# A change to a kernel

A Trainium2 kernel in raw Bass. Each change is traced through the code before it is run; then its result is given, and at the end why.

## The inputs

From the reference program:

~~~python
D_MODEL = 1024
BATCH = 1
SEQ = 512
DEPTH = 1
D_MIX = D_MODEL
D_LRU = D_MIX // 2
LRU_BLOCKS = 8
LRU_BLOCK = D_LRU // LRU_BLOCKS
CONV_WIDTH = 4
LRU_C = 8.0
N_HEADS = 8
N_KV_HEADS = 2
GQA_GROUP = N_HEADS // N_KV_HEADS
HEAD_DIM = (D_MIX - D_LRU) // N_HEADS
D_ATTN = N_HEADS * HEAD_DIM
WINDOW = 128
BLOCK_Q = 128
D_FF = 2816
RMS_EPS = 1e-6
D_IN = 2 * D_LRU + (N_HEADS + 2 * N_KV_HEADS) * HEAD_DIM
MASK_VALUE = -1e30
DEPTH_2 = 2
GRID_W = 64
CTX_LEN = 256
N_MIXERS = 4
D_FF_2 = -(-8 * D_MODEL // (3 * 256)) * 256
DEEPNORM_ALPHA = (2 * DEPTH_2) ** 0.25
DEEPNORM_BETA = (8 * DEPTH_2) ** -0.25
LN_EPS = 1e-5
ROPE_BASE = 10000.0
CHUNK = 64
NEG_INF = -1e30
RET_HEADS = 4
RET_DK = D_MODEL // RET_HEADS
RET_DV = 2 * RET_DK
NA_HEADS = 16
NA_DH = D_MODEL // NA_HEADS
NA_WIN_ROWS = 8
NA_WIN_COLS = 16
NA_QBLOCK_W = 16
NA_BAND_W = NA_QBLOCK_W + NA_WIN_COLS
MLA_HEADS = 16
MLA_NOPE = 64
MLA_ROPE = 32
MLA_V = 64
MLA_Q_LORA = 512
MLA_KV_LORA = 256
MLA_QBLOCK = 128
def setup_inputs(seed=0):
    out = dict(first_inputs(seed))
    for name, value in second_inputs(seed + 1).items():
        if name != "x":
            out[name + "_2"] = value
    return out
def setup_inputs(seed=0):
    import zlib
    import numpy as np
    out = dict(_drawn_inputs(seed))
    spreads = {}
    factors = {'b_rg': 23.322,
     'b_ig': 8.0,
     'ffn2_post_g': 3.373,
     'ada_b_2': 5.858,
     'ln_g_2': 2.856,
     'ln_b_2': 2.764,
     'na_rpb_2': 64.0}
    for name, (base, spread) in spreads.items():
        noise = np.random.default_rng([zlib.crc32(name.encode()), seed]).standard_normal(out[name].shape)
        drawn = base * np.exp(spread * noise) if base else spread * noise
        out[name] = __import__('jax').numpy.asarray(drawn.astype(out[name].dtype))
    for name, factor in factors.items():
        out[name] = (out[name] * factor).astype(out[name].dtype)
    return out
~~~

## The kernel

This version passes the check below. Parts that the changes do not touch are left out, as marked.

~~~python
import itertools
import math
import numpy as np
from collections import deque
from contextlib import ExitStack
import concourse.bass as bass
from concourse import mybir
ALU = mybir.AluOpType
ACT = mybir.ActivationFunctionType
F32 = mybir.dt.float32
F32R = mybir.dt.float32r
P = 128
L = 512
LC = 256
D = 1024
DC = D // P
# ... lines 17 to 24 left out
LN_EPS = 1e-5
# ... lines 26 to 29 left out
SUB2 = ((512, 256), (0, 256), (256, 256))
SUB3 = ((0, 256), (256, 256), (512, 256))
ACC = 12560
LAST_SQ = 6656
# ... lines 34 to 39 stand in the diff
HALF = 20
SUMS = ("T1", "T3", "T2")
PIECES = {384: [("m", 4096)] + [("m", 6656 + 384 * i) for i in (0, 1, 2, 3, 4, 11, 12, 13, 14)] + [
    ("hid", 3072), ("hid", 3456), ("hid", 7168), ("hid", 7552)] + [("m", 6656 + 384 * i) for i in (19, 20, 5, 6, 15, 16, 17, 18, 7, 8, 9, 10)],
# ... lines 44 to 55 left out
MQ, MK, MV, MS, MP, MO, MX = 0, 2048, 2560, 3072, 5120, 7168, 9216
# ... lines 57 to 67 left out
class Signal:
    def __init__(self, sem, step):
        self.sem, self.step, self.n, self.when = sem, step, 0, {}
    def of(self, *keys):
        self.n += self.step
        for k in keys:
            self.when[k] = self.n
        return self.sem, self.step
# ... lines 76 to 88 left out
        self.engine, self.board, self.order, self.passed = engine, board, order, {}
    def play(self, part, items):
        begun = {}
        for it, piece in self.order:
# ... lines 93 to 96 left out
    def wait_ge(self, name, key):
        if not self.board.real:
            return
        s = self.board[name]
        v = s.when[key]
        if self.passed.get(name, 0) < v:
            self.passed[name] = v
            self.engine.wait_ge(s.sem, v)
# ... lines 105 to 113 left out
class Mark:
    def __init__(self, name, plan):
        self.name, self.plan = name, plan
    def of(self, *keys):
        for k in keys:
            self.plan.made[self.name, k] = self.plan.ops[self.plan.engine][-1]
        return self, 0
class Op:
    def __init__(self, engine, item, piece, waits, takes, lasts, table):
        self.engine, self.item, self.piece, self.waits = engine, item, piece, waits
        self.takes, self.lasts, self.table = takes, lasts, table
        self.then, self.due, self.at, self.done = [], LATE, 0.0, False
class Sketch:
    def __init__(self, plan):
        self.plan = plan
    def __getattr__(self, name):
        def take(*a, **k):
            if name != "then_inc":
                self.plan.note(name, k["out"] if "out" in k else a[0], a, k)
# ... lines 133 to 139 stand in the diff
    def __missing__(self, name):
        self[name] = Mark(name, self)
        return self[name]
    def wait_ge(self, name, key):
        own = self.made.get((name, key))
        self.waits.append(own if own and own.engine == self.engine else (name, key))
    def play(self, part, items):
        for it in items:
# ... lines 148 to 151 left out
    def note(self, name, out, a, k):
        n = math.prod(out.shape[1:])
        table = None
        if self.engine == "tensor":
            if name == "transpose" or n == P and a[1].dtype == F32 and a[1].shape[0] == P:
                takes = 109
            elif a[1].dtype == F32R:
# ... lines 159 to 185 left out
        it, piece = self.here
# ... lines 187 to 193 left out
        it = op.item
# ... lines 195 to 199 left out
    def arrange(self):
# ... lines 201 to 220 left out
        turn, left, ready = [], {}, []
# ... lines 222 to 226 left out
        after = {id(a): b for some in self.ops.values() for a, b in zip(some, some[1:])}
        ready = [op for op in every if not left[id(op)]]
# ... lines 229 to 254 left out
        return op.done or op in block or op.engine not in (block[0].engine, "tensor", "sync") and all(self.coming(x, block) for x in op.takes_of)
# ... lines 256 to 259 left out
    def run(self, families):
        heads = {engine: [] for engine in self.ops}
        doing, order = {engine: [] for engine in self.ops}, {engine: [] for engine in self.ops}
        free, table, landed = dict.fromkeys(self.ops, 0.0), None, 0.0
        events, n = [0.0], itertools.count()
        for (engine, _), queue in families.items():
# ... lines 266 to 314 left out
def schedule(known=()):
    items, weights = [], []
    owner, turn, chains = {}, {}, {}
# ... lines 318 to 321 left out
    state = {"coming": 0, "pair": None, "hid_free": [], "misc_free": [], "h_free": [], "acc_free": [], "held": None, "begin": True}
    bank6 = (0, 1, 2, 3, 4, 5)
    def put(kind, **kw):
        items.append(Work(kind=kind, id=len(items), **kw))
        return items[-1]
    def bank(some=bank6):
        i = turn.get(some, 0)
        turn[some] = i + 1
        return some[i % len(some)]
    def from_bank(i):
        turn[bank6] = i
    def seat(b, signal, key):
        before = owner.get(b, [])
        owner[b] = [(signal, key)]
        return before
    def tmp(which, n):
        w = 1 if n <= 256 else 2
        i = -(-ra[which] // w) * w % 4
        ra[which] = i + w
        keys = [(which, i + k) for k in range(w)]
        while any(k in it["keys"] for it in adds for k in keys):
            put("sum", **adds.pop(0))
        return (0 if which == "a" else 1024) + i * 256, [e for k in keys for e in slots.get(k, [])], keys
    def free(keys, *events):
        for k in keys:
            slots[k] = list(events)
    def step(s):
        wait = next(chains[s][1], None)
# ... lines 350 to 426 left out
    def ready(j):
# ... lines 428 to 440 left out
        elif slot in closing:
# ... lines 442 to 528 left out
        for (_, _, nk, src, ((base, emptier, post),)), j in zip(specs, held):
# ... lines 530 to 541 left out
    def rows_by_group(srcs, ver, after, key, dest, order=(4, 5, 0, 1, 2, 3), pairs=False, banks=(), early=0, low_dest=None):
# ... lines 543 to 545 left out
        for i in range(0, 6, size):
            groups = []
            for tt in order[i:i + size]:
                force_tokens(tt * P, P)
                b = banks.pop(0) if banks else bank()
                groups.append(put("group", tt=tt, bank=b, po=0, before=seat(b, "drain_dve" if low_dest else "drain_act", len(items))))
# ... lines 552 to 570 left out
    def sum_add(inst, s, c, tile, ready, square, after=(), late=False):
        it = dict(inst=inst, s=s, c=c, tile=tile, ready=ready, square=square, after=list(after), off=0, keys=[])
        if c < 2 if square else 2 <= c < 4:
            it["after"] += acc_read.get(s, [])
        if square:
            if c >= 2:
                it["off"], it["after"], it["keys"] = tmp("a", 256)
                free(it["keys"], ("acc", (inst, s, c)))
            put("square", **it)
            if c >= 2:
                adds.append(it)
                while len(adds) > (1 if late and c < DC - 1 else 0):
                    put("sum", **adds.pop(0))
        else:
            put("sum", **it)
        if c == DC - 1:
# ... lines 587 to 594 stand in the diff
        i = turn["chain"] = turn.get("chain", 0) + 1
        return (6, 7)[i % 2]
    def root(inst, s, eps, b, before):
        i = turn["root"] = turn.get("root", 0) + 1
        put("root_sum", inst=inst, s=s, eps=eps, bank=b, before=before, col=i % 4 * 2)
        acc_read[s] = [("ps", ("root", inst, s))]
        yield 2.4
        off, after, keys = tmp("b", 256)
        free(keys, ("ps", ("rs", inst, s)))
        put("root_diag", inst=inst, s=s, off=off, after=after, col=i % 4 * 2)
        if inst == "f1p" and s == 0:
            chains[1][0] = 0
            step(1)
        yield 1.2
        put("root_row", inst=inst, s=s, off=off, bank=b)
    def before_norm(inst, s, after):
        for c in range(DC):
            sum_add(inst, s, c, "x", ready_x.pop((inst, c, s)), True)
# ... lines 613 to 623 left out
    def mod_send(c, s, ready, after):
        off, free_before, keys = tmp("a", 256)
        put("mod_send", ver=4, c=c, s=s, ready=ready, after=after, off=off, slot=free_before)
        free(keys, ("h_lo", (4, c, s)))
# ... lines 628 to 633 left out
    def norm_chain(s, inst, post, f_key, x_ready, send):
        b = chain_bank()
        yield from root(inst, s, RMS_EPS, b, seat(b, "f_scaled", (inst, 7, s)))
        for j in range(DC + 3):
# ... lines 638 to 640 left out
                put("norm_add", inst=inst, j=j - 1, s=s, x=x_ready(j - 1, s))
            if j >= 3:
                send(j - 3, s)
# ... lines 644 to 665 stand in the diff
            if c >= 2:
                send(c - 2, s)
            if c < DC + 1:
                yield 0.8
        if out:
            chains[s + 10] = [0.5, later("ln_out", inst=inst, ln=ln, s=s)]
    def after_ln(inst, ver, ln, layer, g):
        def send(c, s):
            who = s // 2
            idx = [k for k, v in enumerate(BEHIND) if v == (layer, who, ln, g)][0]
            uoff, after, ukeys = tmp("a", 256)
            put("ln_send", inst=inst, ver=ver, ln=ln, layer=layer, who=who, g=g, idx=idx, c=c, s=s,
                uoff=uoff, slot=after, after=state["h_free"])
            free(ukeys, ("h_lo", (ver, c, s)))
# ... lines 680 to 694 left out
    def ffn(f, gu, dn, parts, segs, subs, ends, ver, down, scaled, between=None, first=6, whole=1, steps=together, begun=None, per=48, ahead=None, halves=None):
# ... lines 696 to 700 left out
        done, summed_up = itertools.count(), False
# ... lines 702 to 705 left out
        for pi, size in enumerate(parts):
# ... lines 707 to 718 left out
            def up_post(k, pi=pi, over_hid=over_hid):
                def post(g):
                    off, after, keys = tmp("b", g.n)
# ... lines 722 to 807 left out
    def seven_products(f, ver, gu, blocks, n, gates, over_hid, pitch, turned):
        for pi, k, c in (blocks,):
# ... lines 810 to 814 left out
            def product(name, q, x, before):
                j = ops[q]
                ready(j)
                g = put("seven", w=j, slot=where[j], lo=low[j], name=name, f=f, ver=ver, x=x, n=n, bank=banks[name],
                        first=name in ("P1", "P2", "P5"), before=before)
# ... lines 820 to 822 left out
            def snap(name):
                off, after, keys = wide(n, "a")
# ... lines 825 to 830 left out
            def add(name, copied, off, g, out, after=()):
                put("seven_add", key=(*key, name), off=off, g=ids[g], bank=banks[g], n=n, out=out, after=list(after), snap=(*key, copied))
            def up(half, gate, source):
                off, after, keys = wide(n, "b")
# ... lines 835 to 891 left out
    def first_mixer():
# ... lines 893 to 907 left out
        def v_turn(h, b):
# ... lines 909 to 935 left out
        def root_sums(inst, s, b, ks, root=True):
# ... lines 937 to 941 left out
        def root_diag(inst, s, col):
            off, after, keys = tmp("a", 256)
# ... lines 944 to 952 left out
        first = by_steps([projection(8 + c, ("q", c), MQ + c * 512, 0.125) for c in range(4)] +
# ... lines 954 to 1102 left out
    def retention():
# ... lines 1104 to 1109 left out
        keys = {512: (4, 5), 0: (0, 1, 2, 3, 4, 5)}
# ... lines 1111 to 1120 left out
        def queries_keys(h):
            first = {}
# ... lines 1123 to 1199 left out
        ov.update(oc=pro, p=[pro, pro, pro], st=pro, sg={0: pro, 512: pro})
# ... lines 1201 to 1225 left out
    def neighbourhood():
# ... lines 1227 to 1242 left out
        for half in range(2):
# ... lines 1244 to 1264 left out
            def keys(pair):
# ... lines 1266 to 1352 left out
        free([(ab, i) for ab in "ab" for i in range(4)], ("na_ps", ("t", 1, 15, 1)))
# ... lines 1354 to 1398 left out
    def store(c, s):
# ... lines 1400 to 1410 left out
    for it in items:
        if it.kind in ("ada", "load") or it.kind == "prep" and not it.q:
# ... lines 1413 to 1429 left out
class Tiles:
# ... lines 1431 to 1435 left out
        self.TMP, self.PAR, self.CON = sb("tmp", [P, 2840], F32), sb("par", [P, NPAR], F32), sb("con", [P, 386], F32)
        self.MOD, self.ST, self.PS = sb("mod", [P, 264], F32), sb("st", [P, 8], F32), ps("ps", [P, 8, 512], F32)
        self.ident, self.one1024, self.one512 = self.CON[:, 0:128], self.CON[:, 128:256], self.CON[:, 256:384]
# ... lines 1439 to 1441 left out
    def x(self, c, t0, n, inst=""):
        return self.M[:, c * 512 + t0:c * 512 + t0 + n] if inst[:3] in ("l10", "l11") or inst[:3] == "l01" and t0 < 512 else self.X[:, c * 768 + t0:c * 768 + t0 + n]
# ... lines 1444 to 1509 left out
    def tmp(self, o, n):
        return self.TMP[:, o:o + n]
    def rs(self, t0, n):
        return self.TMP[:, 2048 + t0:2048 + t0 + n]
    def sm(self, o, n):
        return self.TMP[:, 2816 + o:2816 + o + n]
    def ps(self, it):
        return self.PS[:, it.bank, it.po:it.po + it.n]
    def root_columns(self, b):
        return self.PS[:, b, 0:256].rearrange("p (i c) -> p i c", c=P)[:, :, 0]
    def root_row(self, b):
        return self.PS[:, b, 256:512]
    def acc(self, s, c):
        part = (c + 1) % 2
        return self.M[:, ACC + s * 512 + part * 256:ACC + s * 512 + (part + 1) * 256]
    def last_square(self, c):
        return self.M[:, LAST_SQ + c * 256:LAST_SQ + (c + 1) * 256]
# ... lines 1527 to 1654 left out
        elif it.kind in ("prep", "ada", "load"):
# ... lines 1656 to 1702 left out
def tensor_program(e, w, S, m, items):
    def products(out, whi, wlo, xhi, xlo, first, last, shared=False):
# ... lines 1705 to 1707 left out
    def wait_all(events):
        for ev in events:
            w.wait_ge(*ev)
# ... lines 1711 to 1749 left out
    def seven(it):
        out = m.PS[:, it.bank, 0:it.n]
        for k in range(4):
            if k:
                yield
            if it.x[0] == "T":
                w.wait_ge("t_lo", (it.f, it.x, k))
# ... lines 1757 to 1764 left out
    def step(it):
        k = it.k
        xhi, xlo = moving(it, k)
        for g in it.groups:
# ... lines 1769 to 1771 left out
            done = products(m.ps(g), m.weight(0, g.slot, k * P, P), m.weight(1, g.slot, k * P, P), xhi, xlo,
                            it.first and not g.po, it.last, True)
            if it.last and g.ends:
                done.then_inc(*S["ps"].of(*g.ends))
    def rows(it):
# ... lines 1777 to 1785 left out
            if k == 7:
                done.then_inc(*S["ps"].of(g.id))
        if it.last and k % 2 == 1 and k < 7:
# ... lines 1789 to 1823 stand in the diff
            done = e.matmul(m.PS[:, it.bank, i * P:(i + 1) * P], m.acc(it.s, 7)[:, i * P:(i + 1) * P], m.one1024,
                            start=True, stop=True, skip_group_check=True)
        done.then_inc(*S["ps"].of(("root", it.inst, it.s)))
    def root_row(it):
        w.wait_ge("root_dve", ("diag", it.inst, it.s))
        for i in range(2):
            done = e.matmul(m.root_row(it.bank)[:, i * P:(i + 1) * P], m.one1024, m.tmp(it.off + i * P, P), start=True, stop=True,
                            skip_group_check=True)
        done.then_inc(*S["ps"].of(("rs", it.inst, it.s)))
    def lru_gate(it):
# ... lines 1834 to 1838 left out
    def v_turn(it):
# ... lines 1840 to 1844 left out
    def att_scores(it):
# ... lines 1846 to 1859 left out
    def att_turn(it):
        s = m.att_w(it.i, it.KT * P)
        for kt in range(it.KT):
# ... lines 1863 to 1866 left out
            done.then_inc(*S["att_ps"].of(("turn", it.i, kt)))
    def att_out(it):
        pp = slice(it.kv * 64, it.kv * 64 + 64)
        w.wait_ge("drain_act", ("v_turn", it.n // 2))
# ... lines 1871 to 1877 left out
    def mix_root(it):
# ... lines 1879 to 1910 left out
    def ret_finish(it):
# ... lines 1912 to 1928 left out
    def na_turn(it):
# ... lines 1930 to 1936 left out
    def na_attend(it):
# ... lines 1938 to 1940 left out
        for kt in range(4):
# ... lines 1942 to 1946 left out
            for hd in range(2):
                v = NVV + t * 512 + (it.c * 2 + hd) * 64
                done = e.matmul(m.PS[hd * 64:hd * 64 + 64, 4 + hd, it.b * P:(it.b + 1) * P], m.at(v, 64),
                                m.na_t(it.to[hd])[:, kt // 2, kt % 2 * P:(kt % 2 + 1) * P], start=kt == 0, stop=kt == 3,
                                skip_group_check=True)
        done.then_inc(*S["na_ps"].of(("o", it.half, it.p)))
# ... lines 1953 to 1959 stand in the diff
    def wait_all(events):
        for ev in events:
            w.wait_ge(*ev)
    def cond(it):
        w.wait_ge("d_cond", it.turn)
        e.activation(m.M[:, COND:COND + 2048], m.M[:, COND:COND + 2048], ACT.Silu).then_inc(*S["cond"].of(it.turn))
    def setup(it):
        e.activation(m.MOD[:, 232:264], m.par("ln_b", 0, 32), ACT.Identity, scale=ALPHA).then_inc(*S["setup_act"].of("lnb"))
    def prep(it):
# ... lines 1969 to 1977 left out
        if it.q[:1] == "S":
            w.wait_ge("wadd", (it.pid, it.q))
# ... lines 1980 to 1984 left out
    def snap(it):
        w.wait_ge("ps", it.g)
        wait_all(it.after)
        e.copy(m.tmp(it.off, it.n), m.PS[:, it.bank, 0:it.n]).then_inc(*S["snap"].of(it.key))
# ... lines 1989 to 1992 left out
    def seven_lo(it):
        key, t = it.key[:3], m.tmp(it.off, it.n)
        w.wait_ge("drain_dve", (*key, "up", it.key[3]))
        wait_all(it.over)
        for out, src in m.token_parts(it, 0, t):
            done = e.copy(out, src)
        done.then_inc(*S["hid_hi"].of((*key, "half", it.key[3])))
    def t_hi(it):
        for i, t in enumerate(SUMS):
            if i:
                yield
            w.wait_ge("t_full", (it.f, t, it.c))
            wait_all(it.after)
            e.copy(m.turned(t, 0, it.c, it.n), m.full(t, it.c, it.n)).then_inc(*S["t_hi"].of((it.f, t, it.c)))
    def t4_hi(it):
        w.wait_ge("t_full", (it.f, "T4", it.c))
        wait_all(it.after)
        e.copy(m.turned("T4", 0, it.c, it.n), m.full("T4", it.c, it.n)).then_inc(*S["t_hi"].of((it.f, "T4", it.c)))
    def square(it):
        src = m.f(it.c, it.s * 256, 256) if it.tile == "f" else m.x(it.c, it.s * 256, 256, it.inst)
# ... lines 2013 to 2021 stand in the diff
    def root_sum(it):
        w.wait_ge("ps", ("root", it.inst, it.s))
# ... lines 2024 to 2029 stand in the diff
        e.activation(m.h(0, it.c, it.s * 256, 256), m.x(it.c, it.s * 256, 256), ACT.Identity, scale=m.par(it.gain, it.c)).then_inc(
            *S["h_hi"].of((it.ver, it.c, it.s)))
    def mod_send(it):
        who, x = it.s // 2, m.x(it.c, it.s * 256, 256)
        scale, bias = m.mod(0, who, 1, it.c), m.mod(0, who, 0, it.c)
        wait_all(it.ready)
        w.wait_ge("mod", (0, "last"))
        wait_all(it.slot)
        e.activation(m.tmp(it.off, 256), x, ACT.Identity, scale=scale, bias=bias).then_inc(*S["h_full"].of((4, it.c, it.s)))
# ... lines 2039 to 2045 left out
    def ln_send(it):
        t = m.x(it.c, it.s * 256, 256, it.inst)
        scale, bias = m.mod(it.layer, it.who, it.g + 1, it.c), m.behind(it.idx, it.c)
        w.wait_ge("ln_t", (it.inst, it.c, it.s))
        w.wait_ge("mod", (it.layer, "last"))
        wait_all(it.slot)
        e.activation(m.tmp(it.uoff, 256), t, ACT.Identity, scale=scale, bias=bias).then_inc(*S["h_full"].of((it.ver, it.c, it.s)))
# ... lines 2053 to 2055 left out
    def ln_out(it):
# ... lines 2057 to 2059 left out
        e.activation(x, x, ACT.Identity, scale=ALPHA, bias=m.alpha_b(it.ln, it.c)).then_inc(*S["x_out"].of((it.inst, it.c, it.s)))
    def store(it):
        x = m.x(it.c, it.s * 256, 256, "l11")
        w.wait_ge("ln_t", ("l11", it.c, it.s))
        e.activation(x, x, ACT.Identity, bias=m.par("ln_b", 24 + it.c)).then_inc(*S["x_out"].of(("l11", it.c, it.s)))
# ... lines 2065 to 2073 left out
    def up(it):
        w.wait_ge("drain_dve", it.g)
        wait_all(it.over)
        e.copy(m.hid(0, it.k, it.pitch, it.t0, it.n), m.tmp(it.off, it.n)).then_inc(*S["hid_hi"].of(it.los[0]))
# ... lines 2078 to 2094 left out
    def lru_gate(it):
# ... lines 2096 to 2119 left out
    def v_turn(it):
        w.wait_ge("att_ps", ("v", it.h))
        e.copy(m.at(MV + it.h * 256, 256), m.PS[:, it.bank, 0:256]).then_inc(*S["drain_act"].of(("v_turn", it.h)))
    def att_scores(it):
# ... lines 2124 to 2135 left out
    def att_turn(it):
# ... lines 2137 to 2142 left out
    def att_sq(it):
        w.wait_ge("drain_dve", ("att_o", it.n, 1))
        w.wait_ge("att_ps", ("s", 7))
        sq = m.mix_sq(4, it.n * P, L).rearrange("p (g t) -> p g t", g=4)
        e.activation(sq, m.att_o(it.n), ACT.Square).then_inc(*S["att_act"].of(("sq", it.n)))
    def lru_sq(it):
# ... lines 2149 to 2151 left out
    def root_sqrt(it):
# ... lines 2153 to 2199 left out
    def ret_copy(it):
# ... lines 2201 to 2206 left out
        for c in range(4):
# ... lines 2208 to 2210 left out
            e.activation(m.tmp(it.offs[c], it.n), m.ret_o(c, it.t0, it.n), ACT.Square).then_inc(*S["ret_act"].of(("sq", it.h, it.t0, c)))
    def ret_finish(it):
# ... lines 2213 to 2215 left out
        e.activation(m.rs(t0, n), m.PS[:, it.bank, 0:n], ACT.Sqrt, bias=m.eps[RMS_EPS]).then_inc(*S["drain_act"].of(("ret_rs", h, t0)))
# ... lines 2217 to 2231 left out
    def na_turn(it):
# ... lines 2233 to 2245 left out
            if hd:
                yield
            e.copy(m.hid(0, k, 512, 0, L)[pp, :], m.PS[pp, 4 + hd, :]).then_inc(*S["na_act"].of(("y", k, hd)))
# ... lines 2249 to 2255 stand in the diff
            "na_turn": na_turn, "na_y": na_y, "snap": snap, "seven_silu": seven_silu, "seven_lo": seven_lo, "t_hi": t_hi, "t4_hi": t4_hi}
    w.wait_ge("d_par", 0)
    w.play(part, items)
def vector_program(e, w, S, m, items):
    def wait_all(events):
        for ev in events:
            w.wait_ge(*ev)
# ... lines 2263 to 2266 left out
    def prep_lo(it):
        j = it.j
        if j in HALVED:
            for half in range(2):
# ... lines 2271 to 2274 left out
                e.tensor_tensor(m.WLO[:, it.slot, some], m.RAW[:, j, some], m.WHI[:, it.slot, some], ALU.subtract).then_inc(
                    *S["lo_dve"].of((j, half), j))
        elif it.lo == "lo_dve":
            n = 512 if it.q else math.prod(it.shape)
            if it.q[:1] == "S":
                w.wait_ge("wadd", (it.pid, it.q))
# ... lines 2281 to 2283 left out
            e.tensor_tensor(m.block(1, it.slot, n), m.raw(it), m.block(0, it.slot, n), ALU.subtract).then_inc(*S["lo_dve"].of(j))
    def wadd(it):
# ... lines 2286 to 2292 left out
        elif it.q == "S1":
            w.wait_ge("wadd", (it.pid, "S3"))
            done = e.tensor_tensor(q21, q21, q22, ALU.add)
        elif it.q == "S2":
            w.wait_ge("wadd", (it.pid, "S3"))
            wait_all(it.taken)
            done = e.tensor_tensor(s2, q22, q11, ALU.subtract)
        else:
            w.wait_ge("wadd", (it.pid, "S2"))
# ... lines 2302 to 2305 left out
    def seven_add(it):
# ... lines 2307 to 2312 left out
    def seven_up(it):
# ... lines 2314 to 2325 left out
    def seven_lo(it):
        key, t = it.key[:3], m.tmp(it.off, it.n)
        w.wait_ge("hid_hi", (*key, "half", it.key[3]))
        for (out, src), (hi, _) in zip(m.token_parts(it, 1, t), m.token_parts(it, 0, t)):
            done = e.tensor_tensor(out, src, hi, ALU.subtract)
        done.then_inc(*S["hid_lo"].of((*key, "half", it.key[3]), *it.los))
    def t_full(it):
# ... lines 2333 to 2338 left out
    def t4_full(it):
# ... lines 2340 to 2344 left out
        e.tensor_tensor(full, m.h(0, it.c + 4, 0, n), m.h(1, it.c + 4, 0, n), ALU.add).then_inc(*S["t_sum"].of((it.f, "T4", it.c)))
        for part in range(2):
            w.wait_ge("t_lo", (it.f, "T2", it.c))
            w.wait_ge("t_sum", (it.f, "T4", it.c) if part == 0 else (it.f, "T4 hi", it.c))
            done = e.tensor_tensor(full, full, m.turned("T2", part, it.c, n), ALU.subtract)
            done.then_inc(*(S["t_full"].of((it.f, "T4", it.c)) if part else S["t_sum"].of((it.f, "T4 hi", it.c))))
    def t4_lo(it):
        w.wait_ge("t_hi", (it.f, "T4", it.c))
        wait_all(it.after)
        e.tensor_tensor(m.turned("T4", 1, it.c, it.n), m.full("T4", it.c, it.n), m.turned("T4", 0, it.c, it.n), ALU.subtract).then_inc(
            *S["t_lo"].of((it.f, "T4", it.c)))
    def t_add(it):
        f11, f12, f22 = (m.full(t, it.c, it.n) for t in SUMS)
        w.wait_ge("t_sum", (it.f, "T2", it.c))
        e.tensor_tensor(f11, f12, f11, ALU.subtract).then_inc(*S["t_full"].of((it.f, "T1", it.c)))
        w.wait_ge("t_full", (it.f, "T1", it.c))
        e.tensor_tensor(f12, f22, f12, ALU.subtract).then_inc(*S["t_full"].of((it.f, "T3", it.c)))
        w.wait_ge("t_full", (it.f, "T3", it.c))
        e.tensor_tensor(f22, f22, f11, ALU.subtract).then_inc(*S["t_full"].of((it.f, "T2", it.c)))
    def t_lo(it):
        for i, t in enumerate(SUMS):
# ... lines 2366 to 2368 left out
            if t == "T1":
                w.wait_ge("t_full", (it.f, "T2", it.c))
            e.tensor_tensor(m.turned(t, 1, it.c, it.n), m.full(t, it.c, it.n), m.turned(t, 0, it.c, it.n), ALU.subtract).then_inc(
                *S["t_lo"].of((it.f, t, it.c)))
    def sums(it):
        if it.c < 2:
            return
        acc, key = m.acc(it.s, it.c), (it.inst, it.s, it.c)
        old = acc
        if it.c >= 4:
            w.wait_ge("acc", (it.inst, it.s, it.c - 2))
        elif it.square:
# ... lines 2381 to 2384 left out
        if it.square:
            w.wait_ge("sq", key)
            src = m.tmp(it.off, 256)
        else:
            wait_all(it.ready)
            src = m.x(it.c, it.s * 256, 256, it.inst)
        e.tensor_tensor(acc, old, src, ALU.add).then_inc(*S["acc"].of(key))
    def sum_both(it):
        acc = m.acc(it.s, 7)
# ... lines 2394 to 2399 stand in the diff
        w.wait_ge("root_act", ("sqrt", it.inst, it.s))
        e.reciprocal(r, r).then_inc(*S["root_dve"].of(("recip", it.inst, it.s)))
        wait_all(it.after)
        w.wait_ge("root_dve", ("recip", it.inst, it.s))
        for i in range(2):
            done = e.tensor_scalar(m.tmp(it.off + i * P, P), m.ident, r[:, i:i + 1], scale, ALU.mult, ALU.mult)
        done.then_inc(*S["root_dve"].of(("diag", it.inst, it.s)))
    def rs_copy(it):
        w.wait_ge("ps", ("rs", it.inst, it.s))
        wait_all(it.after)
        e.tensor_copy(m.rs(it.s * 256, 256), m.root_row(it.bank)).then_inc(*S["rs"].of((it.inst, it.s)))
    def mean(it):
        w.wait_ge("ps", ("mean", it.inst, it.s))
        for c in range(DC):
# ... lines 2414 to 2417 left out
            e.tensor_tensor(x, x, m.PS[:, it.bank, 0:256], ALU.subtract).then_inc(*S["x_mid"].of((it.inst, c, it.s)))
    def rms_send(it):
        hi, lo = m.h(0, it.c, it.s * 256, 256), m.h(1, it.c, it.s * 256, 256)
        w.wait_ge("h_hi", (it.ver, it.c, it.s))
        e.scalar_tensor_tensor(out=lo, in0=m.x(it.c, it.s * 256, 256), scalar=m.par(it.gain, it.c), in1=hi,
                               op0=ALU.mult, op1=ALU.subtract).then_inc(*S["h_lo"].of((it.ver, it.c, it.s)))
    def mod_send(it):
        w.wait_ge("h_full", (4, it.c, it.s))
        w.wait_ge("h_hi", (4, it.c, it.s))
        e.tensor_tensor(m.h(1, it.c, it.s * 256, 256), m.tmp(it.off, 256), m.h(0, it.c, it.s * 256, 256), ALU.subtract).then_inc(
            *S["h_lo"].of((4, it.c, it.s)))
    def norm_apply(it):
        f = m.f(it.j, it.s * 256, 256)
        w.wait_ge(*it.f)
        w.wait_ge("ps", ("rs", it.inst, it.s))
        e.scalar_tensor_tensor(out=f, in0=f, scalar=m.par(it.post, it.j), in1=m.root_row(it.bank), op0=ALU.mult, op1=ALU.mult).then_inc(
            *S["f_scaled"].of((it.inst, it.j, it.s)))
    def norm_add(it):
        x = m.x(it.j, it.s * 256, 256)
        w.wait_ge("f_scaled", (it.inst, it.j, it.s))
        w.wait_ge(*it.x)
# ... lines 2439 to 2445 stand in the diff
    def ln_send(it):
        w.wait_ge("h_full", (it.ver, it.c, it.s))
        w.wait_ge("h_hi", (it.ver, it.c, it.s))
        e.tensor_tensor(m.h(1, it.c, it.s * 256, 256), m.tmp(it.uoff, 256), m.h(0, it.c, it.s * 256, 256), ALU.subtract).then_inc(
            *S["h_lo"].of((it.ver, it.c, it.s)))
    def ada(it):
        w.wait_ge("cond", it.turn)
        w.wait_ge(f"d_ring{it.raw % NR}", it.raw)
        for who in range(2):
# ... lines 2455 to 2458 left out
            e.tensor_tensor_reduce(m.at(ADA_OUT + who * 1024, 1024), m.RAW[:, it.raw % NR, :], m.cond(who), 1.0, 0.0, ALU.mult, ALU.add,
                                   m.mod(it.layer, who, 0, it.c)).then_inc(*S["ada"].of((it.layer, it.c, who)))
    def ada_add(it):
        layer = it.layer
        w.wait_ge("ada", (layer, 47, 1))
        for who in range(2):
            v = m.mod(layer, who, 0, 0, 48)
            e.tensor_tensor(v, v, m.par("ada_b", layer * 48, 48), ALU.add).then_inc(*S["mod"].of((layer, "add", who)))
            w.wait_ge("mod", (layer, "add", who))
            for g in (1, 4):
                v = m.mod(layer, who, g, 0, 8)
                e.tensor_scalar(v, v, 1.0, None, ALU.add).then_inc(*S["mod"].of((layer, "one", who), (layer, "last")))
            w.wait_ge("mod", (layer, "one", who))
            for idx, (lay, wh, ln, g) in enumerate(BEHIND):
                if (lay, wh) == (layer, who):
                    v = m.behind(idx, 0, 8)
                    e.tensor_tensor(v, m.par("ln_b", ln * 8, 8), m.mod(layer, who, g + 1, 0, 8), ALU.mult).then_inc(
                        *S["mod"].of((layer, "b", idx)))
                    w.wait_ge("mod", (layer, "b", idx))
                    e.tensor_tensor(v, v, m.mod(layer, who, g, 0, 8), ALU.add).then_inc(*S["mod"].of((layer, "last")))
    def gate(it):
        if it.scaled:
            s = m.at(GATE + it.slot * 512, it.n)
            w.wait_ge("ps", it.g)
            for h in halves(it.t0, it.n):
                w.wait_ge("rs", (it.f + "p", h))
            wait_all(it.after)
            e.tensor_tensor(s, m.ps(it), m.rs(it.t0, it.n), ALU.mult).then_inc(*S["drain_dve"].of(it.g))
# ... lines 2487 to 2494 left out
        out, ps = t, m.ps(it)
# ... lines 2496 to 2509 left out
        for key in it.f_before:
# ... lines 2511 to 2517 left out
        out, ps, old = x, m.ps(it), x
# ... lines 2519 to 2563 left out
    def scaled(it):
        dst, src, rs = m.at(it.dst, it.n), m.ps(it), m.rs(it.t0, it.n)
# ... lines 2566 to 2614 left out
    def att_scores(it):
# ... lines 2616 to 2644 left out
    def att_out(it):
# ... lines 2646 to 2650 left out
    def att_sum(it):
        sq = m.mix_sq(4, it.n * P, L)
# ... lines 2653 to 2656 left out
    def lru_sum(it):
        sq = m.mix_sq(0, 0, L)
# ... lines 2659 to 2750 left out
    def ret_finish(it):
# ... lines 2752 to 2756 left out
    def ret_recip(it):
        h, t0, rs = it.h, it.t0, m.rs(it.t0, it.n)
# ... lines 2759 to 2774 left out
    def na_q(it):
        w.wait_ge("na_hi", it.g)
        wait_all(it.after)
        e.scalar_tensor_tensor(out=m.na_q(1, it.c, 0, 512), in0=m.PS[:, it.bank, :], scalar=-0.125, in1=m.na_q(0, it.c, 0, 512),
                               op0=ALU.mult, op1=ALU.subtract).then_inc(*S["drain_dve"].of(it.g, ("na_q", it.half, it.c)))
    def na_k(it):
        w.wait_ge("na_hi", it.g)
        wait_all(it.after)
        e.tensor_tensor(m.na_k(1, it.c, it.t0, it.n), m.PS[:, it.bank, 0:it.n], m.na_k(0, it.c, it.t0, it.n), ALU.subtract).then_inc(
            *S["drain_dve"].of(it.g, ("na_k", it.half, it.c, it.t0)))
    def na_scores(it):
        for hd in range(2):
# ... lines 2787 to 2793 left out
            e.tensor_tensor_reduce(m.na_w(k).rearrange("p (a t) -> p a t", a=2), m.PS[:, hd, :].rearrange("p (a t) -> p a t", a=2),
                                   m.na_b(BKIND[it.b], hd), 1.0, 3.0e38, ALU.add, ALU.min, m.na_small(k, 0)).then_inc(
# ... lines 2796 to 2805 left out
    def na_y(it):
        k = it.half * 4 + it.c
        for hd in range(2):
# ... lines 2809 to 2812 left out
            e.tensor_tensor(m.hid(1, k, 512, 0, L)[pp, :], m.PS[pp, 4 + hd, :], m.hid(0, k, 512, 0, L)[pp, :], ALU.subtract).then_inc(
                *S["drain_dve"].of(("na_yh", it.half, it.c, hd), *([("na_y", it.half, it.c)] if hd else [])))
    def na_o(it):
# ... lines 2816 to 2818 left out
        e.scalar_tensor_tensor(out=x, in0=m.ps(it), scalar=m.mod(1, 0, 2, it.j), in1=x, op0=ALU.mult, op1=ALU.add).then_inc(
            *S["drain_dve"].of(it.g, ("l10", it.j, it.s)))
    part = {"setup": setup, "prep_lo": prep_lo, "sum": sums, "sum_both": sum_both, "root_diag": root_diag, "rs_copy": rs_copy, "mean": mean, "rms_send": rms_send,
            "mod_send": mod_send, "norm_apply": norm_apply, "norm_add": norm_add, "ln_apply": ln_apply, "ln_send": ln_send, "ada": ada, "ada_add": ada_add, "gate": gate, "up": up, "up_lo": up_lo,
            "down_f": down_f, "gated": gated, "mix_lambda": mix_lambda, "mix_pad": mix_pad, "scaled": scaled, "conv": conv, "rec_l": rec_l, "rec_c": rec_c,
            "rec_e": rec_e, "rec_g": rec_g, "att_scores": att_scores, "att_probs": att_probs, "att_out": att_out, "att_sum": att_sum, "lru_sum": lru_sum, "mix_apply": mix_apply, "mix_lo": mix_lo,
# ... lines 2825 to 2831 stand in the diff
    def wait_all(events):
        for ev in events:
            w.wait_ge(*ev)
    def prep_lo(it):
        j = it.j
        if it.lo == "lo_pool":
# ... lines 2838 to 2840 left out
            e.tensor_tensor(m.block(1, it.slot, n), m.raw(it), m.block(0, it.slot, n), ALU.subtract).then_inc(*S["lo_pool"].of(j))
    def gate(it):
        if it.scaled:
            s = m.at(GATE + it.slot * 512, it.n)
            w.wait_ge("silu", it.key)
            e.tensor_tensor(s, s, m.rs(it.t0, it.n), ALU.mult).then_inc(
                *S["gate_pool"].of(it.key, *((it.f, "rs", h) for h in halves(it.t0, it.n))))
    def ret_copy(it):
        w.wait_ge("ret_act", ("sq", it.h, it.t0, 3))
        a = m.tmp(it.offs[2], it.n)
        e.tensor_tensor(a, a, m.tmp(it.offs[3], it.n), ALU.add).then_inc(*S["ret_pool"].of(("sb", it.h, it.t0)))
# ... lines 2852 to 2854 left out
    def na_bias(it):
        w.wait_ge("d_misc", "mask2")
        for hd in range(2):
# ... lines 2858 to 2861 left out
            e.tensor_tensor(m.at(NBM + (it.y * 2 + hd) * 256, 256), m.at(NMSK + it.y * 256, 256), m.at(NSTRIP[it.at[hd]] + BOFF[it.y] * 8, 256),
                            ALU.subtract).then_inc(*S["bm"].of((it.half, it.c, it.y, hd)))
# ... lines 2864 to 2887 left out
        S = Board(lambda name: ctx.enter_context(nc.semaphore(name)))
# ... lines 2889 to 2999 left out
~~~

## The check

Each version is built for the chip and then run in the instruction-level simulator with its race detector on. The run must end, and the outputs must be finite and agree with the reference within bounds. A version can fail by a data race, a semaphore race, a deadlock, NaN or inf, wrong values, a read of memory that it has not written, or a refusal by the build. The simulator fills memory that was never written with NaN and refuses most reads of bytes that still belong to an earlier tile.

## Change 1, to the kernel above

~~~diff
--- before.py
+++ after.py
@@ -34,6 +34,7 @@
 GATE = 4608
 COND, ADA_OUT = 6656, 8704
 HALVED = (0, 1)
+SPARED = ()
 HEAD_ORDER = (0, 4, 1, 5, 2, 6, 3, 7)
 BEHIND = [(0, 0, 0, 3), (0, 1, 0, 3), (1, 0, 1, 0), (1, 1, 1, 0), (1, 0, 2, 3)]
 QUADS = ("A11", "S1", "S2", "S4", "S3", "A12", "A22")
@@ -133,7 +134,8 @@
             return self
         return take
 class Plan(dict):
-    FLOATING = ("mean", "root_sum", "root_row", "mix_root", "lru_gate", "att_scores", "att_turn", "att_out", "v_turn", "ret_finish")
+    FLOATING = ("mean", "root_sum", "root_row", "mix_root", "lru_gate", "att_scores", "att_turn", "att_out", "v_turn", "ret_finish",
+                "lead_mean", "lead_root")
     def __init__(self):
         super().__init__()
         self.ops, self.made, self.waits, self.here, self.engine = {}, {}, [], None, None
@@ -587,8 +589,10 @@
             put("sum_both", inst=inst, s=s)
     def summed(inst, s, j, tile, ready, square, chain):
         first = 0 if square else 2
-        if (inst, s, j) != ("l11", 1, DC - 1):
-            sum_add(inst, s, j, tile, ready, square, state["acc_free"] if first <= j < first + 2 else (), True)
+        if (inst, s) == ("l11", 1):
+            last_norm(j, ready)
+            return
+        sum_add(inst, s, j, tile, ready, square, state["acc_free"] if first <= j < first + 2 else (), True)
         if j == DC - 1:
             chains[s] = [4.5 if square and s == 1 else 1.6, chain(s)]
     def chain_bank():
@@ -644,22 +648,46 @@
             if j < DC + 2:
                 yield 1.1
         state["misc_free"] = state["misc_free"] + [("x_sum", (inst, 7, s))]
+    def last_norm(j, ready):
+        if j < 4:
+            sum_add("l11", 1, j, "x", ready, False, state["acc_free"] if j >= 2 else (), True)
+        if j == 3:
+            state["lead"] = b = chain_bank()
+            put("lead_both")
+            put("lead_mean", bank=b, before=seat(b, "x_mid", ("l11z", 7)))
+        for c in range(4) if j == 3 else (j,) if j > 3 else ():
+            put("lead_sub", c=c, bank=state["lead"], ready=ready)
+            put("lead_sq", c=c)
+            if 0 < c < DC - 1:
+                put("lead_add", c=c)
+            if 4 < c < DC - 1:
+                put("lead_rest", c=c)
+        if j < DC - 1:
+            return
+        i = turn["root"] = turn.get("root", 0) + 1
+        b, col = chain_bank(), i % 4 * 2
+        put("lead_root", bank=b, row=state["lead"], before=seat(b, "ln_t", ("l11", 7, 1)))
+        put("lead_shift", bank=b, col=col)
+        put("lead_var", bank=b, col=col)
+        put("lead_sqrt", col=col)
+        off, after, keys = tmp("b", 256)
+        free(keys, ("ps", ("rs", "l11v", 1)))
+        put("root_diag", inst="l11v", s=1, off=off, after=after, col=col)
+        put("root_row", inst="l11v", s=1, off=off, bank=b)
+        for c in range(DC):
+            put("lead_z", c=c, bank=state["lead"], pool=c in SPARED)
+        for c in range(DC):
+            put("ln_apply", inst="l11", ln=3, c=c, s=1, bank=b)
+            put("store", c=c, s=1)
     def layer_norm_chain(s, inst, ln, x_ready, send, out):
         b = chain_bank()
         before = seat(b, "ln_t", (inst, 7, s))
         put("mean", inst=inst, s=s, bank=b, before=before, x=[x_ready(c, s) for c in range(DC)])
         acc_read[s] = [("ps", ("mean", inst, s))]
         for c in range(DC):
-            if (inst, s) == ("l11", 1):
-                put("square", inst="l11v", s=1, c=c, tile="x", ready=[("x_mid", (inst, c, s))], after=[])
-            else:
-                sum_add(inst + "v", s, c, "x", [("x_mid", (inst, c, s))], True)
+            sum_add(inst + "v", s, c, "x", [("x_mid", (inst, c, s))], True)
         yield 6.0
-        before = []
-        if (inst, s) == ("l11", 1):
-            b = chain_bank()
-            before = seat(b, "ln_t", (inst, 7, s))
-        yield from root(inst + "v", s, LN_EPS, b, before)
+        yield from root(inst + "v", s, LN_EPS, b, [])
         for c in range(DC + 2):
             if c < DC:
                 put("ln_apply", inst=inst, ln=ln, c=c, s=s, bank=b)
@@ -1789,35 +1817,37 @@
             done.then_inc(*S["used"].of(j))
     def mean(it):
         out = m.PS[:, it.bank, 0:256]
-        if (it.inst, it.s) == ("l11", 1):
-            w.wait_ge("acc", (it.inst, it.s, 5))
-            wait_all(it.before)
-            e.matmul(out, m.one1024, m.acc(it.s, 5), start=True, stop=False)
-            yield
-            w.wait_ge("acc", (it.inst, it.s, 6))
-            e.matmul(out, m.one1024, m.acc(it.s, 6), start=False, stop=False)
-            yield
-            wait_all(it.x[DC - 1])
-            e.matmul(out, m.one1024, m.x(DC - 1, it.s * 256, 256, it.inst), start=False, stop=True).then_inc(
-                *S["ps"].of(("mean", it.inst, it.s)))
-            return
         w.wait_ge("acc", (it.inst, it.s, "both"))
         wait_all(it.before)
         e.matmul(out, m.one1024, m.acc(it.s, 7), start=True, stop=True).then_inc(*S["ps"].of(("mean", it.inst, it.s)))
+    def by_tokens(bank, o, src, first=False):
+        for i in range(2):
+            done = e.matmul(m.PS[:, bank, o + i * P:o + (i + 1) * P], src[:, i * P:(i + 1) * P], m.one1024,
+                            start=first and i == 0, stop=True, skip_group_check=True)
+        return done
+    def lead_mean(it):
+        w.wait_ge("lead_both", 0)
+        wait_all(it.before)
+        e.matmul(m.PS[:, it.bank, 0:256], m.one1024, m.acc(1, 3), start=True, stop=True).then_inc(*S["ps"].of("lead_mean"))
+    def lead_root(it):
+        w.wait_ge("d_con", 0)
+        w.wait_ge("lead_rest", 6)
+        wait_all(it.before)
+        by_tokens(it.bank, 256, m.acc(1, 2), True)
+        e.matmul(m.PS[:, it.row, 256:512], m.one1024, m.acc(1, 2), start=True, stop=False, skip_group_check=True)
+        yield
+        w.wait_ge("lead_add", 6)
+        by_tokens(it.bank, 0, m.last_square(0))
+        yield
+        y = m.x(7, 256, 256, "l11")
+        w.wait_ge("x_mid", ("l11", 7, 1))
+        by_tokens(it.bank, 256, y).then_inc(*S["ps"].of("lead_shift"))
+        e.matmul(m.PS[:, it.row, 256:512], m.one1024, y, start=False, stop=True, skip_group_check=True).then_inc(*S["ps"].of("lead_row"))
+        yield
+        w.wait_ge("sq", ("l11v", 1, 7))
+        by_tokens(it.bank, 0, m.last_square(7)).then_inc(*S["ps"].of(("root", "l11v", 1)))
     def root_sum(it):
         w.wait_ge("d_con", 0)
-        if (it.inst, it.s) == ("l11v", 1):
-            for c in range(DC):
-                if c:
-                    yield
-                w.wait_ge("sq", (it.inst, it.s, c))
-                if c == 0:
-                    wait_all(it.before)
-                for i in range(2):
-                    done = e.matmul(m.PS[:, it.bank, i * P:(i + 1) * P], m.last_square(c)[:, i * P:(i + 1) * P], m.one1024,
-                                    start=c == 0 and i == 0, stop=c == DC - 1, skip_group_check=True)
-            done.then_inc(*S["ps"].of(("root", it.inst, it.s)))
-            return
         w.wait_ge("acc", (it.inst, it.s, "both"))
         wait_all(it.before)
         for i in range(2):
@@ -1953,7 +1983,8 @@
     part = {"warm": warm, "mm": mm, "seven": seven, "rows": rows, "lru_gate": lru_gate, "v_turn": v_turn,
             "att_scores": att_scores, "att_turn": att_turn, "att_out": att_out, "mix_root": mix_root,
             "ret_score": ret_score, "ret_value": ret_value, "ret_finish": ret_finish, "na_scores": na_scores,
-            "na_turn": na_turn, "na_attend": na_attend, "step": step, "mean": mean, "root_sum": root_sum, "root_row": root_row}
+            "na_turn": na_turn, "na_attend": na_attend, "step": step, "mean": mean, "root_sum": root_sum, "root_row": root_row,
+            "lead_mean": lead_mean, "lead_root": lead_root}
     w.wait_ge("d_par", 0)
     w.play(part, items)
 def scalar_program(e, w, S, m, items):
@@ -2013,9 +2044,7 @@
         key = (it.inst, it.s, it.c)
         wait_all(it.ready)
         wait_all(it.after)
-        if (it.inst, it.s) == ("l11v", 1):
-            e.activation(m.last_square(it.c), src, ACT.Square).then_inc(*S["sq"].of(key))
-        elif it.c < 2:
+        if it.c < 2:
             e.activation(m.acc(it.s, it.c), src, ACT.Square).then_inc(*S["acc_act"].of(key))
         else:
             e.activation(m.tmp(it.off, 256), src, ACT.Square).then_inc(*S["sq"].of(key))
@@ -2024,6 +2053,17 @@
         w.wait_ge("d_con", 0)
         e.activation(m.ST[:, it.col:it.col + 2], m.root_columns(it.bank), ACT.Sqrt, bias=m.eps[it.eps]).then_inc(
             *S["root_act"].of(("sqrt", it.inst, it.s)))
+    def lead_sq(it):
+        w.wait_ge("x_mid", ("l11", it.c, 1))
+        e.activation(m.last_square(it.c), m.x(it.c, 256, 256, "l11"), ACT.Square).then_inc(*S["sq"].of(("l11v", 1, it.c)))
+    def lead_shift(it):
+        w.wait_ge("ps", "lead_shift")
+        e.activation(m.sm(it.col, 2), m.PS[:, it.bank, 256:512].rearrange("p (i c) -> p i c", c=P)[:, :, 0], ACT.Square).then_inc(
+            *S["lead_shift"].of(0))
+    def lead_sqrt(it):
+        r = m.ST[:, it.col:it.col + 2]
+        w.wait_ge("lead_var", 0)
+        e.activation(r, r, ACT.Sqrt).then_inc(*S["root_act"].of(("sqrt", "l11v", 1)))
     def rms_send(it):
         wait_all(it.ready)
         wait_all(it.after)
@@ -2249,7 +2289,7 @@
     part = {"setup": setup, "cond": cond, "prep": prep, "square": square, "root_sum": root_sum, "rms_send": rms_send, "mod_send": mod_send, "alpha": alpha,
             "ln_send": ln_send, "ln_out": ln_out, "store": store, "gate": gate, "up": up, "down_f": down_f, "rows_copy": rows_copy, "mix_lambda": mix_lambda,
             "lru_gate": lru_gate, "rec_t": rec_t, "rec_b": rec_b, "rec_d": rec_d, "rec_f": rec_f, "v_turn": v_turn,
-            "att_scores": att_scores, "att_turn": att_turn, "att_sq": att_sq, "lru_sq": lru_sq, "root_sqrt": root_sqrt,
+            "att_scores": att_scores, "att_turn": att_turn, "att_sq": att_sq, "lru_sq": lru_sq, "root_sqrt": root_sqrt, "lead_sq": lead_sq, "lead_shift": lead_shift, "lead_sqrt": lead_sqrt,
             "mix_apply": mix_apply, "mix_o": mix_o, "ret_setup": ret_setup, "ret_decay": ret_decay, "qk_ctx": qk_ctx, "qk_rope": qk_rope,
             "rows_split": rows_split, "ret_score": ret_score, "ret_g": ret_g, "ret_split": ret_split,
             "ret_copy": ret_copy, "ret_finish": ret_finish, "na_q": na_q, "na_k": na_k, "na_scores": na_scores,
@@ -2394,6 +2434,47 @@
         w.wait_ge("acc", (it.inst, it.s, 6))
         w.wait_ge("acc", (it.inst, it.s, 7))
         e.tensor_tensor(acc, acc, m.acc(it.s, 6), ALU.add).then_inc(*S["acc"].of((it.inst, it.s, "both")))
+    def lead_both(it):
+        acc = m.acc(1, 3)
+        w.wait_ge("acc", ("l11", 1, 2))
+        w.wait_ge("acc", ("l11", 1, 3))
+        e.tensor_tensor(acc, acc, m.acc(1, 2), ALU.add).then_inc(*S["lead_both"].of(0))
+    def lead_sub(it):
+        x = m.x(it.c, 256, 256, "l11")
+        w.wait_ge("ps", "lead_mean")
+        wait_all(it.ready)
+        w.wait_ge("lead_both", 0)
+        e.scalar_tensor_tensor(out=x, in0=m.PS[:, it.bank, 0:256], scalar=-2.0, in1=x, op0=ALU.mult, op1=ALU.add).then_inc(
+            *S["x_mid"].of(("l11", it.c, 1)))
+    def lead_add(it):
+        sq = m.last_square(0)
+        if it.c == 1:
+            w.wait_ge("sq", ("l11v", 1, 0))
+        else:
+            w.wait_ge("lead_add", it.c - 1)
+        w.wait_ge("sq", ("l11v", 1, it.c))
+        e.tensor_tensor(sq, sq, m.last_square(it.c), ALU.add).then_inc(*S["lead_add"].of(it.c))
+    def lead_rest(it):
+        acc = m.acc(1, 2)
+        w.wait_ge("x_mid", ("l11", it.c, 1))
+        if it.c == 5:
+            w.wait_ge("x_mid", ("l11", 4, 1))
+        else:
+            w.wait_ge("lead_rest", 5)
+        e.tensor_tensor(acc, m.x(4, 256, 256, "l11") if it.c == 5 else acc, m.x(it.c, 256, 256, "l11"), ALU.add).then_inc(
+            *S["lead_rest"].of(it.c))
+    def lead_var(it):
+        w.wait_ge("ps", ("root", "l11v", 1))
+        w.wait_ge("lead_shift", 0)
+        e.scalar_tensor_tensor(out=m.ST[:, it.col:it.col + 2], in0=m.root_columns(it.bank), scalar=LN_EPS, in1=m.sm(it.col, 2),
+                               op0=ALU.add, op1=ALU.subtract).then_inc(*S["lead_var"].of(0))
+    def lead_z(it):
+        if it.pool:
+            return
+        x = m.x(it.c, 256, 256, "l11")
+        w.wait_ge("ps", "lead_row")
+        w.wait_ge("x_mid", ("l11", it.c, 1))
+        e.tensor_tensor(x, x, m.PS[:, it.bank, 256:512], ALU.subtract).then_inc(*S["x_mid"].of(("l11z", it.c)))
     def root_diag(it):
         r, scale = m.ST[:, it.col:it.col + 2], 1024.0
         w.wait_ge("d_con", 0)
@@ -2439,7 +2520,10 @@
         e.tensor_tensor(x, x, m.f(it.j, it.s * 256, 256), ALU.add).then_inc(*S["x_sum"].of((it.inst, it.j, it.s)))
     def ln_apply(it):
         x = m.x(it.c, it.s * 256, 256, it.inst)
-        w.wait_ge("x_mid", (it.inst, it.c, it.s))
+        if (it.inst, it.s) == ("l11", 1):
+            w.wait_ge("x_pool" if it.c in SPARED else "x_mid", ("l11z", it.c))
+        else:
+            w.wait_ge("x_mid", (it.inst, it.c, it.s))
         w.wait_ge("ps", ("rs", it.inst + "v", it.s))
         e.scalar_tensor_tensor(out=x, in0=x, scalar=m.par("ln_g", it.ln * 8 + it.c), in1=m.root_row(it.bank),
                                op0=ALU.mult, op1=ALU.mult).then_inc(*S["ln_t"].of((it.inst, it.c, it.s)))
@@ -2825,7 +2909,8 @@
             "ret_setup": ret_setup, "ret_decay": ret_decay, "qk_rope": qk_rope, "qk_lo": qk_lo, "qk_ctx": qk_ctx, "rows_split": rows_split,
             "ret_score": ret_score, "ret_low": ret_low, "ret_y": ret_y, "ret_split": ret_split, "ret_copy": ret_copy,
             "ret_finish": ret_finish, "ret_recip": ret_recip, "na_q": na_q, "na_k": na_k, "na_scores": na_scores, "na_probs": na_probs, "na_y": na_y, "na_o": na_o,
-            "wadd": wadd, "seven_add": seven_add, "seven_up": seven_up, "seven_lo": seven_lo, "t_full": t_full, "t_add": t_add, "t_lo": t_lo, "t4_full": t4_full, "t4_lo": t4_lo}
+            "wadd": wadd, "seven_add": seven_add, "seven_up": seven_up, "seven_lo": seven_lo, "t_full": t_full, "t_add": t_add, "t_lo": t_lo, "t4_full": t4_full, "t4_lo": t4_lo,
+            "lead_both": lead_both, "lead_sub": lead_sub, "lead_add": lead_add, "lead_rest": lead_rest, "lead_var": lead_var, "lead_z": lead_z}
     w.wait_ge("d_par", 0)
     w.play(part, items)
 def gpsimd_program(e, w, S, m, items):
~~~

### Trace

1. The hunks, in order.
- `SPARED = ()`: `pool` is always False, `x_pool` is never waited on.
- `FLOATING` gains `lead_mean`, `lead_root`.
- `summed` sends ("l11", 1) to `last_norm`; no chain is registered for it.
- `last_norm`: `sum_add` for j<4, two chain banks, new items, a `tmp("b", 256)` slot, `ST` and `sm` columns.
- `layer_norm_chain` loses its l11 branches.
- TensorE: new `lead_mean`, `lead_root`; old special cases removed.
- ScalarE: `lead_sq`, `lead_shift`, `lead_sqrt`.
- VectorE: `lead_both`, `lead_sub`, `lead_add`, `lead_rest`, `lead_var`, `lead_z`; `ln_apply` waits on ("l11z", c).

2. Arithmetic. `acc(s, c)` uses part (c+1)%2, so acc(1,2) is part 1 and acc(1,3) is part 0. `sums` returns for c<2; the choice of `old` for c=2,3 is left out, and the sum over all chunks in the passing code needs x0+x2 and x1+x3. `lead_both` gives x0+..+x3; `one1024` gives mA = sum/1024; y = x − 2mA. The y of chunks 0..3 sum to 1024mA − 512·2mA = 0. So mean(y) = sum(y4..y7)/1024, which is `acc(1,2)` (y4+y5+y6) plus y7. The variance E[y²] + eps − mean² is consistent. The shift is an estimate of the mean, so mean² is small against E[y²] and the root's argument stays positive.

3. `ready` in `lead_sub`. At j=3 chunks 0..3 all wait on the `ready` of chunk 3 only. Are x0..x2 final and already summed? `w.wait_ge("lead_both", 0)` follows acc keys 2 and 3, which read x0..x3. This orders the overwrite after those reads. The lines of `sums` that choose `old` for c=2,3 are left out.

4. Banks. `chain_bank` alternates 6, 7 on each call. Call the lead bank A, taken at j=3, and the root bank B, taken at j=7. If no other call falls between, B≠A. The s=0 chain's single call in `layer_norm_chain` happens when the generator first steps; the stepping code is left out. If it fell between, B=A and `before` would be ("x_mid", ("l11z", 7)), a cycle. If it came earlier, B is the s=0 bank and `before` is ("ln_t", ("l11", 7, 0)), a satisfiable wait; the old code took two banks for s=1 in the same pattern of alternation. The printed lines show no cycle.

5. Bank A, TensorE write against VectorE reads. `lead_sub` c reads `PS[:, A, 0:256]` on all 128 partitions for c=0..7. In `lead_root` the first piece waits `w.wait_ge("lead_rest", 6)` and `it.before`, then writes `PS[:, it.row, 256:512]` with `start=True`. What does `lead_rest` 6 cover? It waits on x_mid ("l11", 6, 1), thus `lead_sub` 0..6. `lead_sub` 7 is not covered: `lead_rest` is put only for `4 < c < 7`. `it.before` belongs to bank B. The wait on ("l11", 7, 1) comes two yields later, after this matmul.

6. Is the pair ordered indirectly? `lead_sub` 7 waits on `lead_mean`, on `ready` of chunk 7, and on `lead_both`. None of them follows the `lead_root` matmul unless the `ready` producer waits on a later TensorE signal. Since `lead_root` is in `FLOATING` and is cut at yields, its first piece may be placed ahead of the last chunk's matmuls on TensorE. Then chunk 7's drain waits on a later "ps" increment, and the Trainium skill, "PSUM — Partial Sum Buffer", states that matmuls start and complete in program order, so the write would be done before `lead_sub` 7. Whether `arrange` places it so is left out. Chunk 6's ready, `lead_sub` 6 and two VectorE adds must come first, by which time chunk 7's matmuls are normally issued; then nothing orders the pair. The other direction closes if `lead_sub` 7 is placed ahead of `lead_rest` 6 on VectorE; `last_norm` puts it after.

7. Consequence. The columns are disjoint, 0:256 against 256:512, so no byte is shared and `start=True` clears bits, not data. The same page states that two engines on one bank and quadrant collide even on disjoint columns. The pair is therefore an unguarded bank conflict wherever step 6's indirect order is absent.

8. Bank A later. The second matmul to `it.row` follows the wait on x_mid ("l11", 7, 1), after all `lead_sub`. `lead_z` waits on "lead_row". No other `start=True` hits bank A between the two, so the accumulation holds.

9. Bank B bits. `by_tokens(B, 256, acc, True)` sets start only for i=0: bits cleared, 256:384 written; 384:512 overwrites on clear bits. `last_square(0)` overwrites 0:256; y7 and `last_square(7)` add. Values are right.

10. Bank B, ScalarE read against TensorE write. "lead_shift" increments at the y matmuls. ScalarE `lead_shift` then reads `PS[:, B, 256:512]` columns 256 and 384. TensorE next waits only `("sq", ("l11v", 1, 7))` and writes `PS[:, B, 0:256]`. `lead_sq` 7 is put before `lead_shift`, so the sq wait does not cover the read; the read waits on "lead_shift", not on ("root", "l11v", 1). Could anything else order them? `lead_var` waits on both, but that is afterwards. If `lead_shift` were arranged ahead of `lead_sq` 7 on ScalarE, the sq increment would follow it; `lead_sq` 7 needs only x_mid 7 and so is ready earlier than `lead_shift`, which needs the matmul too. The natural order leaves a ScalarE read and a TensorE write unordered on bank B, all quadrants. This does not depend on TensorE placement: a second bank conflict, in time close together.

11. `root_row` writes B 256:512 after "diag", which follows sqrt, `lead_var`, and so `lead_shift`; the reads of `root_columns` are behind it too. `ln_apply` waits on "rs". Closed by that chain.

12. `lead_z` overwrites x c. Readers: `lead_sq` c, `lead_rest`, the y matmuls. "lead_row" follows `lead_rest` 6, `lead_add` 6 (sq 0..6) and the y matmul itself. For c=7 the ScalarE read in `lead_sq` 7 is waited on by TensorE only after "lead_row" is raised: `w.wait_ge("sq", ("l11v", 1, 7))` stands in the last piece. `lead_z` 7 waits on "lead_row" and x_mid only. It is covered only if `lead_var`, which waits on ("root", "l11v", 1), precedes it on VectorE. It is put earlier, but `lead_z` becomes ready sooner and the arrangement is left out. A possible SBUF race.

13. `lead_rest` 5 overwrites acc(1,2), read by `lead_both`: x_mid 5 follows `lead_sub` 5, which waits on `lead_both`. Closed. `sm(col, 2)` has col ≤ 6, offsets 2816..2823 of 2840, in bounds; earlier users of `sm` are left out. Each new VectorE instruction has at most one PSUM input, and GpSimd receives none.

14. Weighing. Arithmetic, accumulation bits and operands are sound. Three unordered pairs remain: bank A (step 6, depends on placement, met first), bank B (step 10, present in the natural order), and x chunk 7 (step 12, possible). The first two touch disjoint columns, so detection depends on bank-level checking; the check lists bank conflicts as failures. The forecast is a data race, with a pass as the alternative should only bytes be compared.

Verdict before the run: it fails with a data race (chance of passing: 40 in 100).

### Result

The version failed with a data race.

~~~text
PsumBankConflict: PSUM bank conflict (core 0): Activation READ(ps) and the earlier PE WRITE(ps) both use PSUM bank 7, partitions 0-31, and nothing orders them: the earlier instruction is PE instruction #16101 and engine Activation is only synchronized with PE instructions through #16098.
Prior Instruction I-19819 :  PE Matmult out=[dt.float32@ps_set+3712:[[4096, 128], [1, 128]]] in=[dt.float32@t_con_set+128:[[386, 128], [1, 128]], dt.float32@t_m_set+8576:[[14976, 128], [1, 128]]] start_tensor_calc=False stop_tensor_calc=True tile_size=(128, 128) tile_position=(0, 0)  update:S[ps]++1
Current Instruction I-24308 : ACT Activation wait:S[ps]>=868 out=[dt.float32@t_tmp_set+2820:[[2840, 128], [1, 2]]] in=[dt.float32@ps_set+3840:[[4096, 128], [128, 2]], 0, 1, 0] func=ActivationFunctionType.Square  update:S[lead_shift]++1
~~~

## Trying a fix

Step 10 found it. PE #16101, the second `last_square(7)` matmul (`t_m_set+8576`), writes bank 7 while `lead_shift` (I-24308) reads it, synchronized only through #16098. `lead_shift` must wait for the "root" count. Steps 5 and 12 show the same slip and are guarded too.

~~~diff
--- before.py
+++ after.py
@@ -1835,5 +1835,4 @@
         wait_all(it.before)
         by_tokens(it.bank, 256, m.acc(1, 2), True)
-        e.matmul(m.PS[:, it.row, 256:512], m.one1024, m.acc(1, 2), start=True, stop=False, skip_group_check=True)
         yield
         w.wait_ge("lead_add", 6)
@@ -1843,4 +1842,5 @@
         w.wait_ge("x_mid", ("l11", 7, 1))
         by_tokens(it.bank, 256, y).then_inc(*S["ps"].of("lead_shift"))
+        e.matmul(m.PS[:, it.row, 256:512], m.one1024, m.acc(1, 2), start=True, stop=False, skip_group_check=True)
         e.matmul(m.PS[:, it.row, 256:512], m.one1024, y, start=False, stop=True, skip_group_check=True).then_inc(*S["ps"].of("lead_row"))
         yield
@@ -2058,5 +2058,5 @@
         e.activation(m.last_square(it.c), m.x(it.c, 256, 256, "l11"), ACT.Square).then_inc(*S["sq"].of(("l11v", 1, it.c)))
     def lead_shift(it):
-        w.wait_ge("ps", "lead_shift")
+        w.wait_ge("ps", ("root", "l11v", 1))
         e.activation(m.sm(it.col, 2), m.PS[:, it.bank, 256:512].rearrange("p (i c) -> p i c", c=P)[:, :, 0], ACT.Square).then_inc(
             *S["lead_shift"].of(0))
@@ -2474,4 +2474,5 @@
         x = m.x(it.c, 256, 256, "l11")
         w.wait_ge("ps", "lead_row")
+        w.wait_ge("sq", ("l11v", 1, it.c))
         w.wait_ge("x_mid", ("l11", it.c, 1))
         e.tensor_tensor(x, x, m.PS[:, it.bank, 256:512], ALU.subtract).then_inc(*S["x_mid"].of(("l11z", it.c)))
~~~

The "root" count follows every `lead_root` write, and `root_row` comes only after the diagonal, so `lead_shift` reads a quiet bank. The row sum now starts after `lead_sub` 7, and `lead_z` 7 follows `lead_sq` 7. No cycle arises, since "root" needs only squares. The risk lies in unseen users of `sm`, in the output path behind `store`, and in a changed arrangement; these weigh less than the closed orders. Chance of passing: 79 in 100.

The patched version passed the check.

The run bears out the `lead_shift` wait; the chip was not tried. It cures the fault, giving up the overlap of the shift read with the last square matmuls. The row and `lead_z` guards were not tested alone, and for chunks 0 to 6 the latter repeats `lead_add` 6. "needs only squares" is false: `lead_root` also waits for `it.before`, `lead_rest` 6 and x_mid 7. The "lead_shift" count on "ps" is now unused.

## Why change 1 failed

The Trainium skill, "PSUM — Partial Sum Buffer", states that two engines on one bank and quadrant collide even on disjoint columns: the chip raises a collision error and the reader mostly gets wrong data. In the earlier kernel ScalarE read this bank only after ("root", …), which the last square-sum matmul raises, and the next write, `root_row`, waited on "diag".

The trace in hindsight. Step 10 decided it. Step 14 called the bank A pair "met first"; the message reports step 10's pair, and steps 6 and 7 rested on the left-out `arrange`. Both accesses of the bank A pair come before the reported write: the first row matmul is earlier on TensorE, and `lead_sub` 7 raises the x_mid that `lead_root` waits on before its y matmuls. No conflict was reported for them, so step 6's expectation that nothing orders the pair, and step 14's count of it as unordered, did not hold in this run. The patched version orders the pair by printed lines.

The result settles step 14's doubt: the checker compares banks, not only bytes. Step 14 was wrong to say that the check lists bank conflicts; its description names data races but not banks, and only the message shows this. Step 4's cycle, resting on left-out stepping code, stopped neither run. Step 12's race stays open: the patched version adds the wait, so its pass does not tell whether the arrangement already ordered the pair. Steps 2 and 3 also leaned on left-out lines of `sums`.

To carry over. When a change packs two results into disjoint columns of one PSUM bank, check that each access by one engine is ordered, before or after, against every access by another engine to the same bank and quadrant, not only against those to the same columns.
